# A change to a kernel

A Trainium2 kernel in Tile. Each change is traced through the code before it is run; then its result is given, and at the end why.

## The inputs

From the reference program:

~~~python
D_MODEL = 1024
BATCH = 1
SEQ = 1024
DEPTH = 1
DEC_BATCH = 8
DEC_SEQ = 1
PAST_LEN = 2048
PAGE_SIZE = 128
WINDOW = 128
ATT_BLOCK = 128
HEAD_DIM = 64
N_Q_HEADS = 8
N_KV_HEADS = 2
GQA_GROUP = N_Q_HEADS // N_KV_HEADS
ATT_WIDTH = N_Q_HEADS * HEAD_DIM
KV_WIDTH = N_KV_HEADS * HEAD_DIM
N_BUCKETS = 32
MAX_DISTANCE = WINDOW
M_HEADS = 4
M_DV = (D_MODEL // 2) // M_HEADS
M_DK = M_DV // 2
M_WIDTH = M_HEADS * M_DV
M_QK_WIDTH = M_HEADS * M_DK
MLSTM_CHUNK = 64
D_FF = -(-8 * D_MODEL // (3 * 256)) * 256
N_IN = ATT_WIDTH + 2 * KV_WIDTH + 2 * M_QK_WIDTH + 2 * M_WIDTH + 2 * M_HEADS + 2 * D_MODEL
EPS = 1e-6
NEG = -1e30
kernel_name = 'hybrid_swa_sink_mlstm_decoder_step'
_drawn_inputs = setup_inputs
def setup_inputs(seed: int = 0) -> dict:
    key = jax.random.key(seed)
    ks = jax.random.split(key, 24)
    f32 = jnp.float32
    def nrm(k, shape, scale):
        return scale * jax.random.normal(k, shape, f32)
    win_buf = min(WINDOW, PAST_LEN)
    b_if = jnp.stack([nrm(ks[9], (DEPTH, M_HEADS), 0.1),
                      jnp.linspace(3.0, 6.0, M_HEADS)[None, :] + nrm(ks[10], (DEPTH, M_HEADS), 0.1)], axis=1)
    return {
        'x_prompt': nrm(ks[0], (BATCH, SEQ, D_MODEL), 1.0),
        'x_sample': nrm(ks[1], (DEC_BATCH, DEC_SEQ, D_MODEL), 1.0),
        'cache_k_win': nrm(ks[2], (DEPTH, DEC_BATCH, win_buf, N_KV_HEADS, HEAD_DIM), 1.0),
        'cache_v_win': nrm(ks[3], (DEPTH, DEC_BATCH, win_buf, N_KV_HEADS, HEAD_DIM), 1.0),
        'state_mlstm_C': nrm(ks[4], (DEPTH, DEC_BATCH, M_HEADS, M_DV, M_DK), 0.1),
        'state_mlstm_n': nrm(ks[5], (DEPTH, DEC_BATCH, M_HEADS, M_DK), 0.1),
        'state_mlstm_m': nrm(ks[6], (DEPTH, DEC_BATCH, M_HEADS), 1.0),
        'rel_bias': nrm(ks[7], (N_BUCKETS, N_Q_HEADS), 0.1),
        'w_in': nrm(ks[8], (DEPTH, D_MODEL, N_IN), D_MODEL ** -0.5),
        'b_if': b_if,
        'sinks': nrm(ks[11], (DEPTH, N_Q_HEADS), 0.5),
        'g_attn_norm': 1.0 + nrm(ks[12], (DEPTH, D_MODEL), 0.05),
        'g_head': 1.0 + nrm(ks[13], (DEPTH, M_WIDTH), 0.05),
        'w_att_out': nrm(ks[14], (DEPTH, ATT_WIDTH, D_MODEL), ATT_WIDTH ** -0.5),
        'w_mlstm_out': nrm(ks[15], (DEPTH, M_WIDTH, D_MODEL), M_WIDTH ** -0.5),
        'w_out': nrm(ks[16], (DEPTH, D_MODEL, D_MODEL), D_MODEL ** -0.5),
        'g_ffn_norm': 1.0 + nrm(ks[17], (DEPTH, D_MODEL), 0.05),
        'w_gate': nrm(ks[18], (DEPTH, D_MODEL, D_FF), D_MODEL ** -0.5),
        'w_up': nrm(ks[19], (DEPTH, D_MODEL, D_FF), D_MODEL ** -0.5),
        'w_down': nrm(ks[20], (DEPTH, D_FF, D_MODEL), D_FF ** -0.5),
        'g_final': 1.0 + nrm(ks[21], (D_MODEL,), 0.05),
    }
def setup_inputs(seed=0):
    import zlib
    import numpy as np
    out = dict(_drawn_inputs(seed))
    spreads = {}
    factors = {'rel_bias': 7.089, 'sinks': 8.0, 'g_head': 3.493}
    for name, (base, spread) in spreads.items():
        noise = np.random.default_rng([zlib.crc32(name.encode()), seed]).standard_normal(out[name].shape)
        drawn = base * np.exp(spread * noise) if base else spread * noise
        out[name] = __import__('jax').numpy.asarray(drawn.astype(out[name].dtype))
    for name, factor in factors.items():
        out[name] = (out[name] * factor).astype(out[name].dtype)
    return out
~~~

## The kernel

This version passes the check below. Parts that the changes do not touch are left out, as marked.

~~~python
import itertools
import math
from contextlib import ExitStack
import numpy as np
import concourse.bass as bass
import concourse.tile as tile
from concourse import mybir
from concourse._compat import with_exitstack
F32 = mybir.dt.float32
F32R = mybir.dt.float32r
BF16 = mybir.dt.bfloat16
AF = mybir.ActivationFunctionType
# ... lines 13 to 16 left out
P = 128
D = 1024
NP = 1024
NS = 8
NT = NP + NS
CW = 344
NCH = 3
CHUNKS = (0, 344), (344, 688), (688, 1032)
KD = D // P
NB = NP // P
DFF = 2816
# ... lines 28 to 34 stand in the diff
MS = (11, 2, 6)
AS = (6, 4, 2, 1, 2, 1)
ROWS = 8
PER_M = 4.85
Z_OFF = [0, 1, 2, 2, 3, 4, 0]
LAST = (4, 5)
# ... lines 41 to 48 stand in the diff
IN_ORDER = (ET.PE, ET.SP, ET.Pool)
C_Q, C_K, C_V, C_MQ, C_MK, C_MV, C_O, C_I, C_GA, C_GM = (
    0, 512, 640, 768, 1024, 1280, 1792, 2304, 2312, 3336)
def _bucket(dist):
    n = np.maximum(dist, 0)
    nf = np.maximum(n, 1).astype(np.float32)
    big = 16 + (np.log(nf / np.float32(16)) / np.float32(math.log(8.0)) * np.float32(16)).astype(np.int32)
    return np.where(n < 16, n, np.minimum(big, 31))
# ... lines 57 to 73 left out
def decoder_step(ctx, tc, x_prompt, x_sample, cache_k, cache_v, st_c, st_n, st_m, rel_bias, w_in, b_if, sinks,
# ... lines 75 to 84 left out
    wp = ctx.enter_context(tc.tile_pool(name="wp", bufs=2))
# ... lines 86 to 90 left out
    dp = ctx.enter_context(tc.tile_pool(name="dp", bufs=1, space=DRAM))
    def U(name, dt=F32, shape=None):
        return up.tile(shape or [P, NT], dt, tag="u", name=name)
    def T(name, shape, dt=F32):
        return tp.tile(shape, dt, tag="t", name=name)
    def S(name, shape, bufs=None):
        return mp.tile(shape, F32, tag="s_" + name, name=name, **({"bufs": bufs} if bufs else {}))
    def ps_g(name):
        return pg.tile([P, 512], F32, tag="g", name=name)
    def ps_a(name):
        return pa.tile([P, 512], F32, tag="a", name=name)
    def ps_t(name):
        return pt.tile([P, 512], F32, tag="t", name=name)
# ... lines 104 to 117 left out
    gbc = U("gbc", shape=[P, D])
# ... lines 119 to 125 left out
    def x_load(t):
        xt = U(f"x{t}", shape=[P, D])
        sp.dma_start(xt[0:rows[t], :], x_tok[t])
        xs.append(xt)
    class Slice:
# ... lines 131 to 134 left out
        own = False
        def load(self):
            self.st = U("ws_" + self.name, shape=[P, 8 * P]) if self.own else wp.tile([P, 8 * P], F32, tag="ws", name="ws_" + self.name)
            for dst, src in self.srcs:
                sp.dma_start(dst(self.view(self.st)), src)
        def parts(self):
            if self.own:
                return [U(n + self.name, F32R, [P, 8 * P]) for n in ("wh_", "wl_")]
            return [wp.tile([P, 8 * P], F32R, tag=n, name=n + "_" + self.name) for n in ("wh", "wl")]
        def split(self):
            hi, lo = self.parts()
            n = self.nk * self.width
            m = 1 if n < 1024 else 2
            for i in range(m):
                ns = slice(i * n // m, (i + 1) * n // m)
                split(hi[:, ns], lo[:, ns], self.st[:, ns])
            self.w = self.view(hi), self.view(lo)
    class KeptSlice(Slice):
        def split(self):
            Slice.split(self)
# ... lines 155 to 157 left out
    class AgainSlice:
        own = False
        def __init__(self, first, tags):
            self.first, self.tags, self.name = first, tags, first.name + "b"
        def load(self):
            pass
        def split(self):
            t = [wp.tile([P, 8 * P], F32R, tag=tag, name=f"w{'hl'[q]}_{self.name}") for q, tag in enumerate(self.tags)]
# ... lines 166 to 171 left out
    def gemm(ps, w, rhs, cs, tick=None):
# ... lines 173 to 180 left out
        for k in range(n):
            hh, hl = rhs[k]
            passes = [(w[1], hh), (w[0], hl), (w[0], hh)]
            for i, (a, b) in enumerate(passes):
# ... lines 185 to 187 left out
    def split(hi, lo, src):
        act.activation(hi, src, AF.Copy)
        tt(dve, lo, src, hi.bitcast(F32), ALU.subtract)
# ... lines 191 to 198 left out
    class GateSlice(Slice):
        def __init__(self):
            Slice.__init__(self, "if", KD, [(whole, wi[:, C_I:C_I + 8].rearrange("(k p) c -> p k c", p=P))], width=8)
        def split(self):
            big, hi = self.parts()
            pool.memset(big.bitcast(F32), 0.0)
            split(hi[:, 0:64], hi[:, 64:128], self.st[:, 0:64])
            big = big.rearrange("p (k c) -> p k c", c=P)
            for q in range(4):
                pool.tensor_copy(big[:, :, 32 * q:32 * q + 4],
                                hi[:, 64 * (q // 2):64 * (q // 2) + 64].rearrange("p (k c) -> p k c", c=8)[:, :, 4 * (q % 2):4 * (q % 2) + 4].bitcast(F32))
# ... lines 210 to 214 left out
    class Side:
# ... lines 216 to 218 left out
            self.gens.extend(g)
        def step(self, n):
            while n > 0 and self.gens:
                try:
                    next(self.gens[0])
                    n -= 1
                except StopIteration:
                    self.gens.pop(0)
# ... lines 227 to 232 stand in the diff
        n = len(nc.cur_bb.bb.instructions)
# ... lines 234 to 239 stand in the diff
    def start(tiles):
        sl = [p[0] for t in tiles for p in t.prods]
        queue = [w for w in sl if not w.own]
        for t in range(4):
            x_load(t)
            if t == 0:
                sp.dma_start(gbc, g_attn[0].partition_broadcast(P))
        for i in range(FIRST):
            sl[i].load()
            x_load(4 + i)
        x_load(8)
        loads, splits = queue[2:], queue[2:]
# ... lines 252 to 265 left out
        sl[0].split()
        norm_c(2, v2)
        sl[1].split()
        loads.pop(0).load()
        loads.pop(0).load()
        side.add(skewed([(t,) for t in range(3, NB + 1)], [norm_a, norm_b, norm_t, norm_c], [0, 1, 2, 3]), small_loads())
        return sl, loads, splits
    def run(tiles, jobs, sl, loads, splits):
        last = {}
# ... lines 275 to 280 stand in the diff
                started.add(t)
                if tile_.before:
                    tile_.before()
            if tile_.pre:
                tile_.pre(c)
            rate = tile_.per / sum(len(rhs) for _, rhs in tile_.prods)
            def tick():
                acc[0] += rate
                if acc[0] >= 1.0 - 1e-9:
                    acc[0] -= 1.0
                    side.step(1)
            pss = []
            for i, (w, rhs) in enumerate(tile_.prods):
                if tile_.mm:
                    ps = tile_.mm(w, tick)
                else:
# ... lines 297 to 307 stand in the diff
                sl[n + 2].split()
            if n + 1 == START and not mark:
                mark.append(len(nc.cur_bb.bb.instructions))
    def call(f, *a):
        f(*a)
        yield
    def rstd(v):
        dve.tensor_scalar(v, v, 1.0 / D, EPS, op0=ALU.mult, op1=ALU.add)
        tt(pool, v, v, nhalf[0:v.shape[0], 0:v.shape[1]], ALU.pow)
# ... lines 317 to 319 left out
    tiles, jobs = [], []
# ... lines 321 to 331 left out
    def norm_t(t, _=None):
# ... lines 333 to 335 left out
        for g in range(2):
            tps = (ps_t if t % 2 else ps_a)(f"xT{t}_{g}")
# ... lines 338 to 342 left out
    def norm_c(t, vs):
        ts_ = slice(t * P, t * P + rows[t])
        for g in range(2):
            split(hhw[g][:, :, ts_], hlw[g][:, :, ts_], vs[g])
    gcol = kp.tile([P, 12], F32, name="gcol")
    def gcol_job():
        gps = ps_t("gps")
# ... lines 350 to 368 left out
    def gate_rows():
# ... lines 370 to 411 left out
        for j in range(2):
            for u in range(2):
                pool.dma_start(decc[64 * u:64 * u + 64, j, :], d_dec[2 * j + u:2 * j + u + 1, :].to_broadcast([64, 8]))
        yield
        cols = kp.tile([P, NB, 4, 4], F32, name="cols")
        for g in range(2):
            ps = ps_t(f"mc{g}")
            for j in range(4):
# ... lines 420 to 426 stand in the diff
        act.copy(gs, ps3[0:NS, 0:8])
        yield d_bm, decc, cols, gs, d_int
    hm = [U(f"hm{j}") for j in range(4)]
    cst_c = [kp.tile([P, P + 1], F32, name=f"cst{j}") for j in range(2)]
    ahead = {}
    def mlstm_z(c):
        if c in ahead:
            return ahead.pop(c)
# ... lines 435 to 443 left out
    def mlstm_w(c, st):
# ... lines 445 to 447 left out
        main_line(tt, dve, bmb, bmb, maskT.unsqueeze(1).to_broadcast([P, 4, P]), ALU.add)
        for hd in range(4):
            act.activation(bmb[:, hd, :], bmb[:, hd, :], AF.Exp, bias=col[:, 0, hd:hd + 1])
        if c > 0:
            for j in range(2):
                main_line(tt, dve, kq[:, 2 + j, :], kq[:, 2 + j, :], mq[j][:, t0], ALU.mult)
        return bmb, kq, col
    def mlstm_a(c, st):
# ... lines 456 to 460 left out
        for u in range(2):
            o = 64 * u
            sps = ps_a(f"ms{c}_{u}")
# ... lines 464 to 466 left out
        vps = ps_t(f"mvt{c}")
# ... lines 468 to 470 left out
        kps = ps_t(f"mkt{c}")
# ... lines 472 to 476 left out
    def mlstm_b(c, st):
        bmb, va, kq, kw, col = st
        num = T(f"num{c}", [P, 2, 2, P + 1])
        for u in range(2):
            yps = ps_a(f"my{c}_{u}")
# ... lines 482 to 489 left out
    def mlstm_u(c, st):
        num, va, kw, col = st
        ps = ps_a(f"mu{c}")
# ... lines 493 to 520 left out
    def mlstm_d(c, num):
        t0 = slice(c * P, (c + 1) * P)
        hps = ps_t(f"mh{c}")
# ... lines 524 to 527 left out
    def mlstm_state_out():
        for j in range(2):
            ps = ps_t(f"co{j}")
# ... lines 531 to 535 left out
    def mlstm_sample():
# ... lines 537 to 539 left out
        ps1 = ps_t("sp1")
# ... lines 541 to 544 left out
        ps2 = ps_t("sp2")
# ... lines 546 to 551 left out
        dg = dp.tile([2, NS, 4], F32, name="dg")
# ... lines 553 to 555 left out
        for i in range(2):
            pool.dma_start(dg[i], rows_out[3][:, 4 * i:4 * i + 4])
# ... lines 558 to 562 left out
        for i in range(2):
            pool.dma_start(g[:, i:i + 1], rep(dg[i].rearrange("b (h o) -> (b h) o", o=1), 1))
# ... lines 565 to 568 left out
        cc = U("scc", shape=[P, 1024])
        cc2 = U("scc2", shape=[P, 1024])
        t1 = U("st1", shape=[P, 1024])
# ... lines 572 to 579 left out
        main_line(tt, dve, w[:, 0:1], g[:, 2:3], g[:, 1:2], ALU.add)
# ... lines 581 to 586 left out
        main_line(lambda: dve.tensor_scalar(k, k, w[:, 2:3], None, op0=ALU.mult))
# ... lines 588 to 592 left out
        for i in range(2):
            t3 = t1.rearrange("p (v d) -> p v d", d=64)
            c3 = cs[i].rearrange("p (v d) -> p v d", d=64)
            tt(dve, t3, v[:, 16 * i:16 * i + 16].unsqueeze(2).to_broadcast(b3), k.unsqueeze(1).to_broadcast(b3), ALU.mult)
            dve.scalar_tensor_tensor(out=cs[i], in0=cs[i], scalar=w[:, 0:1], in1=t1, op0=ALU.mult, op1=ALU.add)
            sp.dma_start(so[:, i * 1024:(i + 1) * 1024], cs[i])
            yield
            tt(dve, t3, c3, q.unsqueeze(1).to_broadcast(b3), ALU.mult)
            dve.tensor_reduce(num[:, 16 * i:16 * i + 16], t3, axis=AX.X, op=ALU.add)
# ... lines 602 to 613 left out
        ps = ps_t("sps")
# ... lines 615 to 624 left out
        ps4 = ps_t("sph")
# ... lines 626 to 632 left out
    biasp = [U(f"bias{kv}", shape=[P, 4, 256]) for kv in range(2)]
# ... lines 634 to 658 left out
    def bias_tables():
# ... lines 660 to 663 left out
        ps = ps_t("bt")
# ... lines 665 to 675 left out
        ps2 = ps_t("bts")
# ... lines 677 to 679 left out
    vtok = U("vtok", shape=[P, NB, P])
# ... lines 681 to 691 left out
    def v_tokens():
        for g in range(2):
            ps = ps_t(f"vt{g}")
# ... lines 695 to 699 left out
        ps = ps_a("kt")
# ... lines 701 to 705 left out
    def q_parts(i, bp):
        z = T(f"az{i}_{bp}", [P, 2, 256], F32R)
        for kv in range(2):
            hs, ls = (slice(64 * o, 64 * o + 64) for o in (kv, 1 - kv))
            q = qT[i][hs, 2 * bp * P:(2 * bp + 2) * P]
            act.activation(z[hs, kv], q, AF.Copy)
            tt(dve, z[ls, kv], q, z[hs, kv].bitcast(F32), ALU.subtract)
        zq[i, bp] = z
    def attn_a(i, bp):
        prs = [T(f"ap{i}_{bp}_{kv}", [P, 2, 256]) for kv in range(2)]
        z = zq.pop((i, bp))
        pr = lambda n, nk: prs[n // 2][:, n % 2, 0:nk]
        mx = S("amx", [P, 4], 3)
        nks = [P if 2 * bp + u == 0 else 2 * P for u in range(2)]
        spss = [ps_a(f"as{i}_{bp}_{kv}") for kv in range(2)]
        for u in range(2):
            for kv in range(2):
                b, nk = 2 * bp + u, nks[u]
                out = spss[kv][:, u * 256:u * 256 + nk]
                ks_ = slice((b + 1) * P - nk, (b + 1) * P)
                pe.matmul(out, z[:, kv, u * P:(u + 1) * P], ka[kv][:, ks_], start=True, stop=False)
                pe.matmul(out, z[:, kv, u * P:(u + 1) * P], kl[kv][:, ks_], start=False, stop=True)
        for kv in range(2):
            for u in range(2):
# ... lines 730 to 737 stand in the diff
        v2 = lambda t: t.rearrange("p (kv u) -> p kv u", u=2)
        dve.scalar_tensor_tensor(out=v2(nm), in0=v2(mx), scalar=-1.0, in1=hv(nsink), op0=ALU.mult, op1=ALU.min)
        sm = S("asm", [P, 4], 3)
        es = S("aes", [P, 4], 3)
        tt(dve, v2(es), hv(sink), v2(nm), ALU.add)
        act.activation(es, es, AF.Exp)
        for n in range(4):
            nk = nks[n % 2]
            act.activation(pr(n, nk), pr(n, nk), AF.Exp, bias=nm[:, n:n + 1], accum_out=sm[:, n:n + 1])
# ... lines 747 to 752 left out
    def attn_c(i, bp, st):
        prs, nks = st
        pTs = []
        for u in range(2):
            nkb = nks[u] // P
            tps = ps_t(f"at{i}_{bp}_{u}")
# ... lines 759 to 762 left out
            pT = T(f"apt{i}_{bp}_{u}", [P, 512])
# ... lines 764 to 771 left out
    def attn_d(i, bp, st):
        pTs, nks = st
        yps = ps_a(f"ay{i}_{bp}")
        for u in range(2):
            b, nkb = 2 * bp + u, nks[u] // P
# ... lines 777 to 782 left out
        act.copy(yat[i][:, 2 * bp * P:(2 * bp + 2) * P], yps[:, 0:256])
# ... lines 784 to 799 left out
    def attn_sample():
        sc = slice(NP, NT)
        ks = U("ks", shape=[P, NS, P])
        vs = U("vs", shape=[P, NS, P])
        sp.dma_start(ks, cache_k[0].rearrange("b j k d -> j b (k d)"))
        sp.dma_start(vs, cache_v[0].rearrange("b j k d -> j b (k d)"))
        ps = ps_t("snew")
# ... lines 807 to 817 left out
        kst = U("kst", shape=[P, NS, P])
        for g in range(2):
            ps = ps_t(f"kst{g}")
# ... lines 821 to 832 left out
        ps = ps_t("ssT")
# ... lines 834 to 839 left out
        ps = ps_t("ss")
# ... lines 841 to 855 left out
        ps = ps_t("spt")
# ... lines 857 to 861 left out
        ps = ps_t("spv")
# ... lines 863 to 870 left out
    def plain(sl, dst, scale, per, before=None):
# ... lines 872 to 874 left out
        tiles.append(Tile([(sl, h)], evac, per, before))
    rows_out = []
    def rows_job():
# ... lines 878 to 881 left out
        main_line(lambda: rows_out.extend(next(g)))
        for c in range(AHEAD):
            ahead[c] = mlstm_z(c)
        yield
    tiles.append(Tile([(GateSlice(), h)], if_evac, 3))
# ... lines 887 to 892 left out
    def mlstm_start():
        main = skewed([(c,) for c in range(NB)], [mlstm_z, mlstm_a, mlstm_b, mlstm_u, mlstm_c, mlstm_d, mlstm_w], Z_OFF)
        side.add(among(main, mlstm_sample(), EVERY[0]), call(mlstm_state_out), call(k_parts), *[call(q_parts, 0, n) for n in range(LEAD)])
    def attn_start():
        side.drain()
        v_tokens()
        main = skewed([(i, bp) for i in range(4) for bp in range(4)], [attn_a, attn_c, attn_d], A_OFF)
# ... lines 900 to 907 left out
    def o_tile(j):
        def before():
# ... lines 910 to 920 left out
        return Tile([(w1(C_O + j * P, f"o{j}"), h)], evac, PER_A, before)
    tiles.extend(o_tile(j) for j in range(4))
    ym, ya, mixm, mixed = [], [], [None] * KD, []
    def pair_split(dst, src, gate=False):
        def pre(c):
# ... lines 926 to 928 left out
            for j in range(4):
                if gate and c:
                    main_line(lambda: act.activation(zo[j][:, cs], zo[j][:, cs], AF.Sigmoid))
                    head_gate(j, cs)
                split(dst[j][0][:, cs], dst[j][1][:, cs], src[j][:, cs])
        return pre
    def gm_tile(j):
        def before():
# ... lines 937 to 944 left out
        return Tile([(w1(C_GM + j * P, f"gm{j}"), h), (wcols(w_ml[0], 0, 4, j * P, f"wm{j}"), ym)], evac, 0, before, pair_split(ym, hm, True) if j == 0 else None)
    tiles.extend(gm_tile(j) for j in range(KD))
    def ga_tiles(j):
        sgs = []
        def before():
# ... lines 950 to 952 left out
        def evac_gate(c, ps):
            sgs.append(S("sg1", [P, CW], 3))
            act.activation(sgs[-1], ps[:, 0:CW], AF.Sigmoid)
        def evac_product(c, ps):
            cs = slice(c * CW, (c + 1) * CW)
            sg = sgs.pop(0)
            tt(dve, sg, ps[:, 0:CW], sg, ALU.mult)
            tt(dve, mixm[j][:, cs], mixm[j][:, cs], sg, ALU.add)
            if j == KD - 1 and c < 2:
                mix_split(0, 0, range(KD - 1) if c == 0 else [KD - 1])
        def evac(c, ps, ps2):
            evac_gate(c, ps)
# ... lines 965 to 971 stand in the diff
    X = {}
    XG = {}
    mixed = {}
    xr = {}
    ssq = {}
    pools = {}
    def V(name, dt=F32, shape=None):
        return pools["vp"].tile(shape or [P, 4, HB], dt, tag="v", name=name)
    def ps_d(name):
        return pools["pd"].tile([P, 2, 512], F32, tag="d", name=name)
    def cols_of(s, th):
        return slice(th * HT + s * HB, th * HT + (s + 1) * HB)
# ... lines 984 to 993 left out
    def residual():
        for k in range(KD):
            if k % 4 == 0:
                for s in range(2):
                    for th in range(2):
                        X[s, th, k // 4] = U(f"x1_{s}{th}{k // 4}", shape=[P, 4, HB])
            q, o = k // 2, k % 2 * P
            for b0, pieces in PIECES:
                tps = ps_t(f"xr{b0}_{k}")
                for j in range(4):
                    pe.transpose(tps[:, j * P:(j + 1) * P], xr[q, b0 + j][:, o:o + P], ident)
                for c, a, b in pieces:
                    act.copy(X[c % 2, c // 2, k // 4][:, k % 4, a - c * HB:b - c * HB], tps[:, a - b0 * P:b - b0 * P])
                yield
            tps = ps_t(f"xr{NB}_{k}")
            pe.transpose(tps[:, 0:NS], xr[q, NB][0:NS, o:o + P], ident[0:NS, 0:NS])
            act.copy(X[1, 1, k // 4][:, k % 4, HB - NS:HB], tps[:, 0:NS])
# ... lines 1011 to 1013 left out
    def mix_split(s, th, ks):
        for kh in range(2):
            for n in "hl":
                if (n, s, th, kh) not in mixed:
                    nm = f"m{n}{s}{th}{kh}"
                    mixed[n, s, th, kh] = U(nm, F32R, [P, 4, HB]) if (s, th) == (0, 0) else V(nm, F32R)
        for k in ks:
            hi, lo = (mixed[n, s, th, k // 4][:, k % 4, :] for n in "hl")
            split(hi, lo, mixm[k][:, cols_of(s, th)])
    def mix_rest():
        for th in range(2):
            for k in range(0, KD, 4):
                mix_split(1, th, range(k, k + 4))
                yield
    d_x1 = [dp.tile([P, NT], F32, name=f"d_x1_{j}") for j in range(KD)]
    def wo_start():
        early.close()
        banks.close()
# ... lines 1032 to 1037 stand in the diff
    kept = {}
    def wo_tile(s, j):
        if s == 0:
            w = kept[j] = KeptSlice(f"wo{j}", KD, [(whole, w_out[0][:, j * P:(j + 1) * P].rearrange("(k p) c -> p k c", p=P))])
        else:
            w = AgainSlice(kept[j], ("ws", "ws") if j in (0, 3, 5, 7) else ("wh", "wl"))
        def before():
            if s == 0 and j == 0:
                wo_start()
# ... lines 1047 to 1051 left out
            if j == 0:
                ssq[s] = T(f"ssq{s}", [P, 2, HB])
            if j % 4 == 0:
                for th in range(2):
                    XG[s, th, j // 4] = U(f"xg{s}{th}{j // 4}", shape=[P, 4, HB])
            if s == 0 and j == 7:
                UP[0].load_x()
                UP[0].load_y()
        def half(ps, w_, th, tick):
            for k in range(KD):
                hi, lo = (mixed[n, s, th, k // 4][:, k % 4, :] for n in "hl")
                for i, (a, b) in enumerate(((w_.w[1], hi), (w_.w[0], lo), (w_.w[0], hi))):
                    pe.matmul(ps[:, th, 0:HB], a[:, k, :], b, start=(k == 0 and i == 0), stop=(k == KD - 1 and i == 2))
                if k % 2:
                    tick(k)
        def add_half(ps, th):
            x = X[s, th, j // 4][:, j % 4, :]
            tt(dve, x, ps[:, th, 0:HB], x, ALU.add)
            q = ssq[s][:, th] if j == 0 else T(f"sq{s}{j}{th}", [P, HB])
# ... lines 1071 to 1074 left out
        def mm(w_, tick):
            ps = ps_d(f"wo{s}_{j}")
            for th in range(2):
                half(ps, w_, th, lambda k: tick())
# ... lines 1079 to 1089 left out
        def mm_last(w_, tick):
            pss = [ps_d(f"wo{s}_{j}{th}") for th in range(2)]
            half(pss[0], w_, 0, lambda k: None)
# ... lines 1093 to 1097 left out
            main_line(first)
            half(pss[1], w_, 1, lambda k: main_line(rr_sums, 1, 0) if k == 3 else None)
# ... lines 1100 to 1104 left out
        def after():
            if j % 4 == 3 and (s, j) != (1, KD - 1):
                x1_store(s, j // 4)
            if s == 1 and j in EARLY_OPS:
                main_line(UP[0].prep, *EARLY_OPS[j])
                main_line(prep_rest)
        if (s, j) == (1, KD - 1):
            return Tile([(w, [None] * KD)], evac_last, 6, before, None, mm_last, after)
        return Tile([(w, [None] * KD)], evac, 6, before, None, mm, after)
# ... lines 1114 to 1117 left out
    tiles.extend(wo_tile(s, j) for s in range(2) for j in range(KD))
    TB = {}
# ... lines 1120 to 1127 left out
    def rr_sums(s, th):
        ps = ps_t(f"rs{s}{th}")
        sums_, last_ = ssq[s]
        for i, (o, n) in enumerate(BLK):
            for q, t in enumerate((sums_[:, th], last_[th])):
# ... lines 1133 to 1137 left out
    def rr_diag(s, th):
        dg = T(f"dg{s}{th}", [P, HB])
        for i, (o, n) in enumerate(BLK):
            dve.tensor_scalar(dg[0:n, o:o + n], ident[0:n, 0:n], rr[s, th][0:n, i:i + 1], None, op0=ALU.mult)
        return dg
    def rr_rows(s, th, dg):
        ps = ps_t(f"rr{s}{th}")
        for o, n in BLK:
            pe.matmul(ps[:, o:o + n], ones[0:n, :], dg[0:n, o:o + n], start=True, stop=True)
        return ps
    def f_gen(s, th, kh, ps):
        x = XG[s, th, kh]
        tt(dve, x, x, ps[:, 0:HB].unsqueeze(1).to_broadcast([P, 4, HB]), ALU.mult)
    class Blocks:
        def __init__(self, s):
            self.s = s
            self.b11, self.b12, self.b21, self.b22 = XG[s, 0, 0], XG[s, 1, 0], XG[s, 0, 1], XG[s, 1, 1]
        def t1(self):
            tt(dve, self.b11, self.b12, self.b11, ALU.subtract)
        def t2(self):
            self.t2_ = V(f"t2_{self.s}")
            tt(dve, self.t2_, self.b22, self.b11, ALU.subtract)
        def t3(self):
            tt(dve, self.b12, self.b22, self.b12, ALU.subtract)
        def t4(self):
            tt(dve, self.b21, self.b21, self.t2_, ALU.subtract)
        def src(self, n):
            return (self.b11, None, self.b21, self.b11, self.b12, self.b22, self.b21)[n] if n != 1 else self.t2_
        def hi(self, n):
            mk = V if n in (0, 2, 1, 4) else (lambda a, dt: U(a, dt, [P, 4, HB]))
            t = mk(f"Th{n}_{self.s}", F32R)
            TB[self.s, n] = t, mk(f"Tl{n}_{self.s}", F32R)
            act.activation(t, self.src(n), AF.Copy)
        def lo(self, n):
            hi, lo = TB[self.s, n]
            tt(dve, lo, self.src(n), hi.bitcast(F32), ALU.subtract)
    def norm2(s):
# ... lines 1175 to 1181 left out
        rows_ = []
        for th in range(2):
            rows_.append(rr_rows(s, th, rr_diag(s, th)))
            yield
        B = Blocks(s)
        f = lambda th, kh: f_gen(s, th, kh, rows_[th])
        for steps in ((lambda: f(0, 0), lambda: B.hi(0), lambda: f(0, 1)), (lambda: B.hi(2), lambda: B.lo(0), lambda: f(1, 0)),
                      (lambda: B.lo(2), B.t1, lambda: f(1, 1)), (B.t2, lambda: B.hi(1), B.t3), (lambda: B.hi(4), lambda: B.lo(1), lambda: B.hi(3)),
                      (lambda: B.lo(4), lambda: B.hi(5), B.t4), (lambda: B.lo(3), lambda: B.hi(6)), (lambda: B.lo(5), lambda: B.lo(6))):
# ... lines 1191 to 1193 left out
    SEQ = (2, 1, 4, 3, None, 5, 6)
    pend = []
    class Visit:
        def __init__(self, name, nk, half):
            self.name, self.nk, self.half = name, nk, half
            self.ops, self.sums, self.box = {}, {}, {}
        def load_x(self):
            self.X = U(f"X{self.name}", shape=[P, 2 * self.nk * P])
            self.fill(self.X, 0)
        def load_y(self):
            if self.half:
                self.Y = U(f"Y{self.name}", shape=[P, 2 * self.nk * P])
            else:
                self.Y = wp.tile([P, 2 * self.nk * P], F32, tag="ws", name=f"Y{self.name}")
            self.fill(self.Y, 1)
# ... lines 1209 to 1215 left out
                self.sums[i] = T(f"S{i}{self.name}", [P, self.nk, P])
                tt(dve, self.sums[i], a, b, op)
            return self.sums[i]
        def prep(self, *ns):
            for n in ns:
                if n in (0, 2, 6):
                    src = self.blk(*{0: (0, 0), 2: (0, 1), 6: (1, 1)}[n])
                else:
# ... lines 1224 to 1230 stand in the diff
                self.ops[n] = o
        def view(self, t, sets):
            return t[:, sets[0]:sets[-1] + 1, 0:HB]
        def small(self, name, sets):
            return T(f"{name}{self.name}_{sets[0]}", [P, len(sets), HB])
        def product(self, n, sets):
            bank = "b" if n == 2 else "d" if n in (4, 6) else "a"
            first = n in (0, 2, 4)
# ... lines 1239 to 1241 left out
            for s in sets:
                for k in range(self.nk):
                    hi, lo = self.act(n, s, k)
                    for i, (a, b) in enumerate(((o[:, 1, k], hi), (o[:, 0, k], lo), (o[:, 0, k], hi))):
                        pe.matmul(ps[:, s, 0:HB], a, b, start=(first and k == 0 and i == 0), stop=(k == self.nk - 1 and i == 2),
                                  skip_group_check=not first)
    def prep_rest():
        while pend:
            lo, src, hi = pend.pop(0)
            tt(dve, lo, src, hi.bitcast(F32), ALU.subtract)
    class UpVisit(Visit):
# ... lines 1253 to 1255 left out
        def fill(self, t, kh):
            v = t.rearrange("p (w k c) -> p w k c", w=2, c=P)
            for i, w in enumerate((w_gate, w_up)):
# ... lines 1259 to 1263 left out
        def after(self, n, sets):
            box, now, later = self.box, [], []
            s0, s1 = sets[0], sets[-1] + 1
            get = lambda b: self.view(box[b], sets)
            if n == 0:
                box["p1"] = self.small("p1", sets)
                now.append(lambda: act.copy(box["p1"], get("a")))
            elif n == 2:
                box["s1"] = self.small("s1", sets)
                (later if sets == (0,) else now).extend([lambda: tt(dve, box["s1"], get("b"), box["p1"], ALU.add),
                                                         lambda: act.activation(box["s1"], box["s1"], AF.Silu)])
            elif n == 1:
                box["U2"] = self.small("U2", sets)
                now.append(lambda: act.copy(box["U2"], get("a")))
            elif n == 3:
                box["V"] = self.small("V", sets)
                now.append(lambda: act.copy(box["V"], get("a")))
                def c22():
                    if "uu" not in box:
                        box["uu"] = U(f"uu{self.m}", shape=[P, 2, 2, HB])
                    tt(dve, box["uu"][:, 1, s0:s1], get("d"), box["V"], ALU.add)
                later.append(c22)
            elif n == 5:
                box["s2"] = self.small("s2", sets)
                now.append(lambda: act.activation(box["s2"], get("a"), AF.Silu))
                later.append(lambda: tt(dve, box["uu"][:, 1, s0:s1], box["uu"][:, 1, s0:s1], box["s2"], ALU.mult))
            elif n == 6:
                u1 = box["uu"][:, 0, s0:s1]
                now.append(lambda: tt(dve, u1, get("d"), box["U2"], ALU.add))
                later.append(lambda: tt(dve, u1, u1, box["s1"], ALU.mult))
            return now, later
# ... lines 1295 to 1302 left out
    class DownVisit(Visit):
# ... lines 1304 to 1306 left out
        def load_x(self):
            pass
        def load_y(self):
            t = wp.tile([P, 4 * self.nk * P], F32, tag="ws", name=f"Y{self.name}")
            self.XY = t.rearrange("p (e k c) -> p e k c", e=2, c=2 * P)
            src = w_down[0][2 * self.i0 * P:2 * (self.i0 + self.nk) * P, 2 * self.q * P:2 * (self.q + 1) * P]
            for e in range(2):
                sp.dma_start(self.XY[:, e], src.rearrange("(k e p) c -> e p k c", e=2, p=P)[e])
        def blk(self, r, c):
            return self.XY[:, c, :, r * P:(r + 1) * P]
        def act(self, n, s, k):
            return tuple(t[:, s * HB:(s + 1) * HB] for t in TA[self.i0 + k, n])
        def after(self, n, sets):
            box, now, later = self.box, [], []
# ... lines 1321 to 1323 left out
            if n == 0:
                now.append(lambda: add(0, 0, get("a")))
            elif n == 2:
                now.append(lambda: add(0, 0, get("b")))
            elif n == 1:
                box["U2"] = self.small("U2", sets)
                now.append(lambda: act.copy(box["U2"], get("a")))
                later.append(lambda: add(1, 0, box["U2"]))
            elif n == 3:
                box["V"] = self.small("V", sets)
                now.append(lambda: act.copy(box["V"], get("a")))
                later.append(lambda: add(1, 1, box["V"]))
                later.append(lambda: add(1, 1, get("d")))
            elif n == 5:
                now.append(lambda: add(0, 1, get("a")))
            elif n == 6:
                now.append(lambda: add(1, 0, get("d")))
            return now, later
    d_t = [dp.tile([2, P, 7, HT], F32, name=f"d_t{i}") for i in range(NPAIR)]
    d_u = {m: dp.tile([2, P, NT], F32, name=f"d_u{m}") for m in range(2 * NPAIR, NM)}
    class Pair:
        def __init__(self, i, e, o):
            self.i, self.e, self.o = i, e.flat(), o.flat()
        def new(self, name, shape, mk=V, dt=F32R):
            return mk(f"{name}_{self.i}", dt, shape)
# ... lines 1349 to 1382 left out
    class KeptPair(Pair):
        def s0(self):
            self.t12 = self.new("t12", [P, 2, HT], V, F32)
            tt(dve, self.t12[:, 0], self.e[:, 1], self.e[:, 0], ALU.subtract)
            tt(dve, self.t12[:, 1], self.o[:, 1], self.t12[:, 0], ALU.subtract)
        def parts(self, name, src, a, b):
            hi, lo = self.new("h" + name, [P, 2, HT]), self.new("l" + name, [P, 2, HT])
            act.activation(hi, src, AF.Copy)
            TA[self.i, a] = hi[:, 0], lo[:, 0]
            TA[self.i, b] = hi[:, 1], lo[:, 1]
            return lambda: tt(dve, lo, src, hi.bitcast(F32), ALU.subtract)
        def s1(self):
            l12 = self.parts("12", self.t12, 3, 1)
            self.t34 = self.new("t34", [P, 2, HT], V, F32)
# ... lines 1397 to 1403 left out
        def s2(self):
            self.rest.append(self.parts("o", self.o, 2, 5))
            self.rest.pop(0)()
        def s3(self):
            self.rest.append(self.parts("34", self.t34, 4, 6))
            self.rest.pop(0)()
        def s4(self):
            self.rest.pop(0)()
        def s5(self):
            pass
    def u_split(v):
        flat = v.box["uu"].rearrange("p a b c -> p (a b c)")
        hi = V(f"uh{v.m}", F32R, [P, NT])
        def a():
            act.activation(hi, flat, AF.Copy)
            pool.dma_start(d_u[v.m][0], hi.bitcast(F32))
        def b():
            tt(dve, flat.bitcast(F32R), flat, hi.bitcast(F32), ALU.subtract)
            pool.dma_start(d_u[v.m][1], flat.bitcast(F32))
        return a, b
    def x1_load(j, mk):
        x1[j] = mk(f"x1_{j}", F32, [P, NT])
        sp.dma_start(x1[j], d_x1[j])
    TILES = [[(k, n) for n in (0, 2, 1, 4, 3, 5, 6) for k in SETS[g] if k != KEPT] for g in range(len(SETS))]
    HOME = ["V" * 7, "U" * 11 + "V" * 3, "V" * 13 + "U", "U" * 10 + "V" * 4, "V" * 12 + "U" * 2]
    def t_load(g, a, b):
        for i in range(a, min(b, len(TILES[g]))):
            p, n = TILES[g][i]
            t = (V if HOME[g][i] == "V" else U)(f"ta{p}_{n}", F32R, [P, 2, HT])
            sp.dma_start(t.bitcast(F32), d_t[p][:, :, POS[n], :].rearrange("q p c -> p q c"))
            TA[p, n] = t[:, 0], t[:, 1]
    UP = [UpVisit(m) for m in range(NM)]
    DOWN = [DownVisit(g, q) for g in range(len(SETS)) for q in range(KD // 2)]
    VL = UP + DOWN
    tail = [wcols(w_down[0], 2 * NPAIR * P, 2, g * 512, f"wl{g}", 512) for g in range(2)]
    for t in tail:
        t.own = True
    tail_u = []
    def tail_load():
        for m in range(2 * NPAIR, NM):
            t = [V(f"tu{q}{m}", F32R, [P, NT]) for q in range(2)]
# ... lines 1445 to 1447 left out
    def ml(f, *a):
        return lambda: main_line(f, *a)
    def hooks_of(i):
        hk = {j: [] for j in range(-1, 7)}
        v = VL[i]
        hk[0].append(ml(v.prep, 6))
        if i + 1 < len(VL):
            for j, n in zip(range(1, 7), (0, 2, 1, 4, 3, 5)):
                hk[j].append(ml(VL[i + 1].prep, n))
        else:
            hk[1].append(ml(prep_rest))
        if i + 2 < len(VL):
            hk[1].append(VL[i + 2].load_y)
            hk[5].insert(0, VL[i + 2].load_x)
        if i < NM - 2 and i % 2 == 0 and i >= 2 or i == NM - 1:
            def start(i=i):
                p = (KeptPair if i == NM - 1 else Pair)((i - 2) // 2, VL[(i - 2) // 2 * 2], VL[(i - 2) // 2 * 2 + 1])
                main_line(p.s0)
                for j, s in zip(range(2, 7), (p.s1, p.s2, p.s3, p.s4, p.s5)):
                    hk[j].append(ml(s))
            hk[1].append(start)
        if i in (NM + 1, NM + 2):
            def start(i=i):
                a, b = u_split(VL[i - 3])
                hk[2].append(ml(a))
                hk[3].append(ml(b))
            hk[1].append(start)
        if i == NM - 2:
            hk[2].append(lambda: t_load(0, 0, 2))
            hk[5].append(lambda: t_load(0, 2, 4))
            hk[6].append(lambda: t_load(0, 4, 6))
        if i == NM - 1:
            hk[0].append(lambda: (t_load(0, 6, 7), x1_load(0, V), x1_load(1, V)))
            hk[5].append(lambda: x1_load(2, U))
# ... lines 1482 to 1493 stand in the diff
        if i == len(VL) - 2:
            hk[1].extend([lambda: tail[0].load(), lambda: tail[1].load()])
        if i == len(VL) - 1:
            hk[0].append(ml(tail[0].split))
            hk[1].append(ml(tail[1].split))
        return hk
    def feed_forward():
        side.drain()
        dg, rows_ = [], []
        B = Blocks(1)
        hk = {j: [] for j in range(-1, 7)}
        def hook(i, *f):
# ... lines 1506 to 1518 stand in the diff
        later = []
        def step(v, n, sets, hk_, first):
# ... lines 1521 to 1529 stand in the diff
                for g in later:
                    main_line(g)
                later[:] = lag
                for g in now:
                    main_line(g)
        for idx, (v, sets, own, nxt, hk) in enumerate(items):
            if hk is None:
# ... lines 1537 to 1545 stand in the diff
                else:
                    step(v, n, sets, hk[j], idx == 0)
        for g in later:
            main_line(g)
        for j in range(KD):
            assert x1[j] is not None
    jobs.extend((t, c) for c in range(NCH) for t in range(FIRST))
    jobs.extend((t, c) for t in range(FIRST, len(tiles)) for c in range(1 if tiles[t].mm else NCH))
    for t in tiles[2:FIRST]:
        t.prods[0][0].own = True
# ... lines 1556 to 1560 left out
    gf = U("gf", shape=[P, D])
# ... lines 1562 to 1564 left out
    def fin_half(t, g):
        n = rows[t]
        if g == 0:
            fin[t] = U(f"yo{t}", shape=[P, D]), sq.tile([P, 3], F32, tag="fss", name=f"fss{t}", bufs=3), [], len(fin)
        ot, ss, pss, pos = fin[t]
        ps = (ps_a, ps_t)[pos % 2](f"yt{t}_{g}")
# ... lines 1571 to 1580 left out
    def fin_out(t):
        n = rows[t]
        ot, ss, pss, pos = fin[t]
        dve.scalar_tensor_tensor(out=ot[0:n, 0:512], in0=pss[0][0:n, :], scalar=ss[0:n, 2:3], in1=gf[0:n, 0:512],
                                 op0=ALU.mult, op1=ALU.mult)
        act.activation(ot[0:n, 512:D], pss[1][0:n, :], AF.Copy, scale=ss[0:n, 2:3])
        tt(pool, ot[0:n, 512:D], ot[0:n, 512:D], gf[0:n, 512:D], ALU.mult)
        sp.dma_start(y_tok[t], ot[0:n, :])
    def fin_gain(t, g):
        n = rows[t]
        ot, ss, pss, pos = fin[t]
        gs = slice(g * 512, (g + 1) * 512)
        tt(dve, ot[0:n, gs], pss[g][0:n, :], gf[0:n, gs], ALU.mult)
    def fin_last(t):
        n = rows[t]
        ot, ss, pss, pos = fin[t]
        dst = y_tok[t].rearrange("t (g d) -> g t d", g=2)
        dve.tensor_scalar(ot[0:n, 0:512], ot[0:n, 0:512], ss[0:n, 2:3], None, op0=ALU.mult)
# ... lines 1599 to 1608 stand in the diff
            yield
# ... lines 1610 to 1616 stand in the diff
        hi, lo = tail[j // 4].w
        js = slice((j % 4) * P, (j % 4 + 1) * P)
        ps = ps_g(f"fl{j}_{a}")
        gemm(ps, (hi[:, :, js], lo[:, :, js]), tail_u, cs)
        tt(dve, x1[j][:, cs], ps[:, 0:wid], x1[j][:, cs], ALU.add)
    def fl_tail():
        for a, wid, toks in ((0, 512, (0, 1, 2, 3)), (768, 264, (8, 6, 7)), (512, 256, LAST)):
            for j in range(KD):
# ... lines 1625 to 1634 left out
        main_line(last_rows, *toks)
# ... lines 1636 to 1649 left out
    for n, i in enumerate(nc.cur_bb.bb.instructions):
# ... lines 1651 to 1663 left out
def kernel(**inputs):
# ... lines 1665 to 1673 left out
    for name in _INS:
        a = _np.ascontiguousarray(inputs[name])
        arrays[f"in_{name}_dram"] = a
        args.append(nc.dram_tensor(f"in_{name}_dram", a.shape, _mybir.dt.from_np(a.dtype), kind="ExternalInput").ap())
    for i, (shape, dtype) in enumerate(_OUTS):
        dt = _mybir.dt.from_np(_np.dtype(dtype))
        args.append(nc.dram_tensor(f"out_{i}_dram", shape, dt, kind="ExternalOutput").ap())
# ... lines 1681 to 1684 left out
~~~

## The check

Each version is built for the chip and then run in the instruction-level simulator with its race detector on. The run must end, and the outputs must be finite and agree with the reference within bounds. A version can fail by a data race, a semaphore race, a deadlock, NaN or inf, wrong values, a read of memory that it has not written, or a refusal by the build. The simulator fills memory that was never written with NaN and refuses most reads of bytes that still belong to an earlier tile. Tile gives a tile its slot at its first write; tiles of one tag take their slots in the order in which the code first writes them, while other ready work may be reordered; a deadlock over slots is found when the kernel is built.

## Change 1, to the kernel above

~~~diff
--- before.py
+++ after.py
@@ -28,7 +28,7 @@
 NEG = -1e30
 EPS = 1e-6
 NM = DFF // P
-EARLY_OPS = {3: (1,), 4: (5, 0), 5: (2,), 6: (4, 3, 6)}
+EARLY_OPS = {3: (1,), 4: (5, 0), 5: (2, 4), 6: (3, 6)}
 HB = 258
 HT = NT // 2
 FIRST = 4
@@ -41,8 +41,8 @@
 WARM = (22, 3, 3, 4)
 START = 4
 PER_A = 2.7
-AHEAD = 1
-LEAD = 1
+AHEAD = 2
+LEAD = 3
 A_OFF = [0, 2, 3]
 EVERY = (2, 2)
 ET = mybir.EngineType
@@ -227,6 +227,7 @@
         def drain(self):
             self.step(1 << 30)
     side = Side()
+    late = []
     mark = []
     line = set()
     def main_line(f, *a):
@@ -234,6 +235,7 @@
         f(*a)
         line.update(range(n, len(nc.cur_bb.bb.instructions)))
     class Tile:
+        last_first = False
         def __init__(self, prods, evac, per=0.0, before=None, pre=None, mm=None, after=None):
             self.prods, self.evac, self.per, self.before, self.pre, self.mm, self.after = prods, evac, per, before, pre, mm, after
     acc = [0.0]
@@ -275,6 +277,10 @@
         for n, (t, c) in enumerate(jobs):
             last[t] = n
         started = set()
+        def next_split():
+            main_line(splits.pop(0).split)
+            if loads:
+                loads.pop(0).load()
         for n, (t, c) in enumerate(jobs):
             tile_ = tiles[t]
             if t not in started:
@@ -297,11 +303,11 @@
                     ps = ps_g(f"{w.name}_{c}")
                     gemm(ps, w.w, rhs, slice(*CHUNKS[c]), tick)
                 pss.append(ps)
-                if last[t] == n and splits and not w.own:
-                    main_line(splits.pop(0).split)
-                    if loads:
-                        loads.pop(0).load()
+                if last[t] == n and splits and not w.own and not tile_.last_first:
+                    next_split()
             main_line(tile_.evac, c, *pss)
+            if last[t] == n and tile_.last_first:
+                late.append(next_split)
             if tile_.after:
                 tile_.after()
             if n + 2 < FIRST and len(sl) > FIRST and not mark:
@@ -420,7 +426,7 @@
                 pe.transpose(ps[:, j * P:(j + 1) * P], rw[:, (4 * g + j) * P:(4 * g + j + 1) * P], ident)
             for j in range(4):
                 dve.tensor_copy(cols[:, 4 * g + j], ps[:, j * P:(j + 1) * P].rearrange("p (q r) -> p q r", r=32)[:, :, 0:4])
-        ps3 = ps_t("sp3")
+        ps3 = ps_a("sp3")
         pe.transpose(ps3[0:NS, 0:4], igr[0:4, NP:NT], ident[0:4, 0:4])
         pe.transpose(ps3[0:NS, 4:8], lfr[0:4, NP:NT], ident[0:4, 0:4])
         gs = kp.tile([NS, 8], F32, name="gs")
@@ -730,8 +736,8 @@
                 n, nk = 2 * kv + u, nks[u]
                 dve.tensor_tensor_reduce(out=pr(n, nk), in0=spss[kv][:, u * 256:u * 256 + nk], in1=biasp[kv][:, i, 256 - nk:256],
                                          scale=1.0, scalar=NEG, op0=ALU.add, op1=ALU.max, accum_out=mx[:, n:n + 1])
-        n = 4 * i + bp + LEAD
-        if n < 16:
+        n = 4 * i + bp + 1
+        if LEAD <= n < 16:
             q_parts(n // 4, n % 4)
         nm = S("anm", [P, 4], 3)
         hv = lambda t: t.rearrange("p (kv i) -> p kv i", i=4)[:, :, i:i + 1].to_broadcast([P, 2, 2])
@@ -965,7 +971,9 @@
             evac_product(c, ps2)
         prods = (w1(C_GA + j * P, f"ga{j}"), h), (att_slice(j), ya)
         if j == KD - 1:
-            return Tile([prods[0]], evac_gate, 0, before), Tile([prods[1]], evac_product, 0)
+            two = Tile([prods[0]], evac_gate, 0, before), Tile([prods[1]], evac_product, 0)
+            two[1].last_first = True
+            return two
         return Tile(list(prods), evac, 0, before, pair_split(ya, yat) if j == 0 else None),
     for j in range(KD):
         tiles.extend(ga_tiles(j))
@@ -1032,6 +1040,7 @@
         pools["vp"] = ctx.enter_context(tc.tile_pool(name="vp", bufs=18, side="right", reuse_waits="tile"))
         pools["pd"] = stage3.enter_context(tc.tile_pool(name="pd", bufs=3, space=PSUM, reuse_waits="tile"))
         main_line(mix_split, 0, 1, range(KD))
+        late.pop()()
         res = residual()
         side.add(itertools.islice(res, 6), mix_rest(), res)
     stage3 = ExitStack()
@@ -1224,7 +1233,7 @@
                     src = self.weight_sum({1: 2, 3: 1, 4: 3, 5: 4}[n])
                 nm, sh = f"op{n}{self.name}", [P, 2, self.nk, P]
                 tag = {0: "wh", 4: "wh", 2: "wl", 3: "wl"}.get(n)
-                o = wp.tile(sh, F32R, tag=tag, name=nm) if tag else U(nm, F32R, sh)
+                o = V(nm, F32R, sh) if self.half and n in (3, 4) else wp.tile(sh, F32R, tag=tag, name=nm) if tag else U(nm, F32R, sh)
                 act.activation(o[:, 0], src, AF.Copy)
                 prep_rest()
                 pend.append((o[:, 1], src, o[:, 0]))
@@ -1482,12 +1491,12 @@
             hk[6].append(lambda: x1_load(3, U))
         if i >= NM:
             g, q = divmod(i - NM, 4)
-            if g == 0 and 0 < q < 3:
-                hk[0].append(lambda: x1_load(2 * q + 2, U))
-                hk[3].append(lambda: x1_load(2 * q + 3, U))
+            if g == 0 and q < 2:
+                hk[0].append(lambda: x1_load(2 * q + 4, U))
+                hk[3].append(lambda: x1_load(2 * q + 5, U))
             if g + 1 < len(SETS):
-                for j, a in {0: ((2, 0), (4, 1), (6, 2)), 1: ((1, 3), (3, 4), (4, 5), (6, 6)),
-                             2: ((1, 7), (2, 8), (4, 9), (6, 10)), 3: ((1, 11), (2, 12), (3, 13))}[q]:
+                for j, a in {0: ((2, 0), (5, 1)), 1: ((1, 2), (4, 3), (6, 4)), 2: ((1, 5), (2, 6), (4, 7), (5, 8), (6, 9)),
+                             3: ((1, 10), (2, 11), (3, 12), (4, 13))}[q]:
                     hk[j].append(lambda a=a: t_load(g + 1, a, a + 1))
         if i == len(VL) - 3:
             hk[5].append(tail_load)
@@ -1506,13 +1515,15 @@
             hk[i].extend(ml(g) for g in f)
         f = lambda th, kh: f_gen(1, th, kh, rows_[th])
         main_line(lambda: dg.append(rr_diag(1, 0)))
+        UP[1].load_x()
         hook(-1, lambda: rows_.append(rr_rows(1, 0, dg[0])), lambda: rr_sums(1, 1), lambda: x1_store(1, 1))
-        hook(0, lambda: f(0, 0), lambda: B.hi(0), lambda: dg.append(rr_diag(1, 1)), lambda: f(0, 1), lambda: B.hi(2), lambda: B.lo(0), lambda: B.lo(2))
-        hk[0].append(lambda: (UP[1].load_x(), UP[1].load_y()))
-        hook(1, lambda: rows_.append(rr_rows(1, 1, dg[1])), lambda: f(1, 0), B.t1, lambda: f(1, 1), B.t2)
-        hook(3, lambda: B.hi(3), B.t3)
-        hook(5, lambda: B.hi(1), lambda: B.hi(4), lambda: B.lo(1), lambda: B.lo(4), lambda: B.lo(3))
-        hook(6, lambda: UP[1].prep(0), prep_rest, lambda: B.hi(5), B.t4, lambda: B.lo(5), lambda: B.hi(6), lambda: B.lo(6))
+        hk[-1].append(UP[1].load_y)
+        hook(0, lambda: f(0, 0), lambda: B.hi(0), lambda: f(0, 1), lambda: B.hi(2), lambda: dg.append(rr_diag(1, 1)), lambda: B.lo(0), lambda: B.lo(2))
+        hook(1, lambda: rows_.append(rr_rows(1, 1, dg[1])))
+        hook(3, lambda: f(1, 0), B.t1, lambda: UP[1].prep(0), prep_rest, lambda: f(1, 1))
+        hook(6, B.t2, B.t3)
+        more = [(0, (lambda: B.hi(1), lambda: B.hi(4), lambda: B.lo(1))), (1, (lambda: B.hi(3), lambda: B.lo(4), lambda: B.lo(3))),
+                (2, (lambda: B.hi(5), lambda: B.lo(5), B.t4)), (3, (lambda: B.hi(6), lambda: B.lo(6)))]
         items = [(UP[0], (0,), True, None, hk)]
         for i, v in enumerate(VL):
             items.append((v, (1,) if i == 0 else (0, 1), i == 0, VL[i + 1] if i + 1 < len(VL) else None, None))
@@ -1521,9 +1532,9 @@
             v.product(n, sets)
             now, lag = v.after(n, sets)
             if first:
-                for g in now + later:
+                for g in now + (lag if n == 3 else []) + later:
                     main_line(g)
-                later[:] = lag
+                later[:] = lag if n != 3 else []
             for h in hk_:
                 h()
             if not first:
@@ -1537,9 +1548,11 @@
                 hk = hooks_of(idx - 1)
                 if idx == 1:
                     hk[0], hk[1] = hk[0][1:], hk[1][1:]
+                    for j, g in more:
+                        hk[j][:0] = [ml(x) for x in g]
             if own:
                 step(v, 0, sets, hk[-1], idx == 0)
-            for j, n in enumerate(SEQ):
+            for j, n in enumerate(SEQ if idx != 1 else (2, None, 1, 4, 3, 5, 6)):
                 if n is None:
                     if nxt:
                         step(nxt, 0, (0, 1), hk[j], idx == 0)
@@ -1599,10 +1612,10 @@
         act.activation(ot[0:n, 512:D], ot[0:n, 512:D], AF.Copy, scale=ss[0:n, 2:3])
         sp.dma_start(dst[0], ot[0:n, 0:512])
         act.dma_start(dst[1], ot[0:n, 512:D])
-    late = []
+    held = []
     def fin_late():
-        if late:
-            fin_out(late.pop())
+        if held:
+            fin_out(held.pop())
     def finish(toks):
         for t in toks:
             fin_half(t, 0)
@@ -1610,7 +1623,7 @@
             fin_half(t, 1)
             fin_stat(t)
             fin_late()
-            late.append(t)
+            held.append(t)
             yield
     def fl_job(j, a, wid):
         cs = slice(a, a + wid)
~~~

### Trace

1. Hunks in order.
- `EARLY_OPS`: op 4 of `UP[0]` moves from wo step 6 to step 5; op 3 stays in step 6.
- `AHEAD` 1 to 2, `LEAD` 1 to 3: early `mlstm_z` and `q_parts`, tag "t" tiles.
- `late`, `last_first`, `next_split`: one weight split (tags "wh", "wl") and one load (SP) are deferred.
- `ps3`: from `ps_t` to `ps_a`, PSUM.
- `attn_a`: index of the next `q_parts`.
- Last `ga` tile: flag set; `wo_start`: `late.pop()()`.
- `prep`: ops 3 and 4 of a `half` visit go to the "v" tag.
- `hooks_of`: times of `x1_load` and `t_load`.
- `feed_forward`: hooks, `more`, the early `c22`, another product order for `idx == 1`.
- `late` in the finish becomes `held`.

2. `q_parts`. The start makes blocks 0, 1, 2. In `attn_a`, `n = 4 * i + bp + 1`, guarded by `LEAD <= n < 16`. Block 0 gives n=1, skipped; block 1 gives 2, skipped; block 2 gives 3, made; block 14 gives 15, made; block 15 gives 16, skipped. Each `zq.pop((i, bp))` finds its key exactly once. Are the source columns written? Block 2 reads `qT[0]` columns 512 to 767, after `k_parts` and `q_parts(0, 0)` in the side queue, so later than a read that already existed. The q tile's evacuation is not printed, so the chunk boundary at 688 stays slightly open. Tiles of tag "t": three z plus two `prs` in block 0, fewer z afterwards, against six `prs` with two z and two `pT`, then with one z and four `pT`, in the steady state. No new peak there.

3. `mlstm_z(1)` ahead. `ahead[c]` is filled for 0 and 1 and popped by `if c in ahead`. `mlstm_w(1)` still does the multiply by `mq` at its old time. The body of `mlstm_z` is left out; `rows_out` is filled before the loop.

4. `ps3` has the same [P, 512] F32 shape; both transposes write before `act.copy(gs, ...)` reads. No engine or dtype changes.

5. Deferred split. The lead in `splits` is two slices, so the last tile with `att_slice(7)` would pop `wo1`; it now appends `next_split`. The next job is wo(0,0), whose `before` calls `wo_start`, which pops it. `wo1` is thus split before its first matmul, and wo(0,0) itself pops `wo2`. Count and order are preserved. `early.close()` runs before it, but `Slice.parts` takes its tiles from `wp`, entered in `ctx`. The list has one entry and one pop; the finish now uses `held`, so the names do not mix.

6. V ops: legal shape? [P, 2, 4, 128] F32R is 4096 bytes against 4*258*4 = 4128 of a V tile. ACT and DVE write SBUF, PE reads it. Which visits have `half` is left out; `UP[0]` must be among them for this to have its purpose.

7. V slots during wo s=1, 18 in total. `mixed` of s=1 holds 8, `Th/Tl` 0, 2, 1, 4 of s=0 hold 8, giving 16; `t2_0` is 17 and op4 18. Op3 in step 6 needs `t2_0` gone. Its last reader is `t4` in `norm2(0)`, side work printed before the tail of that generator. It is ready without op3, so the slot frees.

8. V slots in `feed_forward`. After wo(1,7) the 8 `mixed` tiles go. Live: 8 of s=0, op3 and op4 of `UP[0]`: 10. Hook 0 adds `Th0, Tl0, Th2, Tl2`: 14. Hook 6 adds `t2_1`: 15. In `more`, j=0: `Th1`, `Th4`, `Tl1`: 18. At j=1, `B.lo(4)` first writes `Tl4`: 19. Does this close a cycle? op4 frees only after product 4, which reads `Tl4`; op3 frees after product 3, later on PE. Only `t2_1` can go; its readers are `hi(1)`, `lo(1)` and `t4`, and `B.t4` is traced at j=2, behind `lo(4)`. So `t4` must pass `lo(4)` on DVE.

9. Can it pass? `t4` reads `b21` and `t2_1`, with `hi(2)` and `lo(2)` done in hook 0; it takes no slot and depends on nothing after `lo(4)`. `IN_ORDER = (ET.PE, ET.SP, ET.Pool)` leaves out DVE, and ready work may be reordered, so on that list `t4` issues while `lo(4)` lacks a slot. The use of `line` in lines 1651 to 1663 is left out; if it chains main-line DVE work, the build would find a deadlock. The printed lines do not show such a chain.

10. Data order in `feed_forward`. Hook 0 scales `b11`, takes hi 0, scales `b21`, takes hi 2, then both lo parts. Hook 3 scales `b12`, then `t1` overwrites `b11` after `lo(0)`; then `b22`. Hook 6 does `t2`, then `t3`. After that hi/lo 1, 4, 3, 5 read their final sources; `t4` follows `lo(2)` and precedes `hi(6)`. In the new order (2, None, 1, 4, 3, 5, 6), product 1 at j=2 needs lo(1) from j=0; 4 at j=3 needs lo(4) from j=1; 3 at j=4 needs j=1; 5 at j=5 needs j=2; 6 at j=6 needs j=3. All are written before being read.

11. `UP[1]` product 0 at j=1 reads op 0, prepared with `prep_rest` in hook 3, after `load_x` and `load_y`. The slices `hk[0][1:]` and `hk[1][1:]` drop `prep(6)` of `UP[0]` and `prep(0)` of `UP[1]`, both done; `more` is inserted afterwards, so nothing of it is dropped. On tag "wh", op4's absence leaves a second slot for `UP[1]` op 0.

12. PSUM. Tag "d" has three tiles of two banks. In `idx == 1`: a, b, the next visit's a; then product 4 needs a fourth, and b is free once the immediate `s1` add for sets (1,) has read it. The Trainium skill's PSUM page says a start clears bits over a whole bank and quadrant; each box is its own tile, so product 1 still accumulates on its own a.

13. Early `c22`. At n=3 in the first item it follows the copy of V and precedes product 6, reading d after product 4 only. `later[:]` is emptied at n=3, so it does not run twice. The lagging `s1` multiply of the first item runs at the step of product 0, before `box["s1"]` is replaced at n=2.

14. `UP[1].load_x()` now precedes `x1_store(1, 1)`. Could SP wait for a slot that the store frees? The "u" count is left out; about 15 tiles are live, and the down phase needs more (11 for set 1, six `x1`, and ops). This closes as probable.

15. Down loads. `x1_load` gives 4, 5 at q=0 and 6, 7 at q=1: each once. `t_load` indices: 0, 1; 2 to 4; 5 to 9; 10 to 13: fourteen, each later than before. Product 0 of the next group at q=3, j=4 needs only entries 0 and 1. V and U pressure falls, except U at q=0, 4 instead of 3, after the UP phase frees twelve.

16. Weighing. No data, value or bank fault was found. The riskiest access is the first write of `Tl4_1`, the nineteenth V tile; it closes by `t4` being free on DVE, since `IN_ORDER` omits that engine. The remaining doubt is a build-time deadlock there if unseen lines chain the main line. The forecast is a pass, with deadlock as the alternative.

Verdict before the run: it passes the check (chance of passing: 66 in 100).

### Result

The version deadlocked.

~~~text
DeadlockException: Deadlock detected!
Tile Tl4_1_7944 (needed by I-7978, InstTensorTensor from kernel.py::105) is waiting for a slot of tag 'v' of pool 'vp' (bufs=18); all of that tag's slots are held by Th0_0_7281, Th0_1_7811, Th1_0_7334, Th1_1_7940, Th2_0_7306, Th2_1_7815, Th4_0_7344, Th4_1_7943, Tl0_0_7282, Tl0_1_7812, Tl1_0_7335, Tl1_1_7941, Tl2_0_7307, Tl2_1_7816, Tl4_0_7345, op3f0_7675, op4f0_7612, t2_1_7907.
If the tiles on a line above must be live at the same time, raise bufs= for their tag or give some of them another tag.
  line 1694, in kernel: with _tile.TileContext(nc) as tc:
~~~

## Trying a fix

Steps 8 and 9 found it: `Tl4_1` is the nineteenth tile against bufs=18. `t2_1_7907` is the one holder that could go, but its last reader `B.t4` is traced at j=2, behind `B.lo(4)`; unseen ordering likely keeps it there. `B.t4` must come first.

~~~diff
--- before.py
+++ after.py
@@ -1523,6 +1523,6 @@
         hook(3, lambda: f(1, 0), B.t1, lambda: UP[1].prep(0), prep_rest, lambda: f(1, 1))
         hook(6, B.t2, B.t3)
-        more = [(0, (lambda: B.hi(1), lambda: B.hi(4), lambda: B.lo(1))), (1, (lambda: B.hi(3), lambda: B.lo(4), lambda: B.lo(3))),
-                (2, (lambda: B.hi(5), lambda: B.lo(5), B.t4)), (3, (lambda: B.hi(6), lambda: B.lo(6)))]
+        more = [(0, (lambda: B.hi(1), lambda: B.hi(4), lambda: B.lo(1))), (1, (lambda: B.hi(3), B.t4, lambda: B.lo(4), lambda: B.lo(3))),
+                (2, (lambda: B.hi(5), lambda: B.lo(5))), (3, (lambda: B.hi(6), lambda: B.lo(6)))]
         items = [(UP[0], (0,), True, None, hk)]
         for i, v in enumerate(VL):
~~~

`t4` then follows `lo(1)` and `lo(2)`, frees `t2_1`, and `Tl4_1` takes its slot: exactly 18. It still precedes `hi(6)`, the next reader of `b21`, so values hold. Open risk: if later visits are also `half`, their op 3 and op 4 compete with the 16 Th/Tl tiles and the Pair tiles for the same tag; a second deadlock could then show. A pass is likelier. Chance of passing: 73 in 100.

The patched version passed the check.

The run confirms that `B.t4` ahead of `B.lo(4)` returns the slot in time; it does not explain why DVE kept the old order, since the lines that could show it, 1651 to 1663 with their use of `line` and `IN_ORDER`, are left out, and the patched version was not run on a chip. The patch cures the fault. It gives up the later place of `B.t4`, now traced before the lo parts 4, 3 and 5, and leaves no spare "v" slot at that write. The deadlock that the forecast feared, a guess at which visits are `half`, did not come.

## Why change 1 failed

The deciding rule is the slot count in the message together with the order that the build must keep, here likely the traced order, by an ordering in left-out lines: a slot returns only after its tile's last accessor. Before the change ops 3 and 4 lay in "wl" and "wh", so the sixteen Th/Tl tiles and `t2_1` made 17, one below the limit, and the late `B.t4` did no harm.

On a chip. The build stops while the instructions are being ordered, so no program exists and nothing reaches a chip.

The trace in hindsight. Step 8 counted correctly and reached "`Tl4`: 19". Step 9 then dismissed it, because `IN_ORDER = (ET.PE, ET.SP, ET.Pool)` omits DVE. A list of engines forced into order does not show that another engine's later instruction will be issued while an earlier one lacks a slot. Step 16 repeated this as the closing line.

Step 6 left open whether `UP[0]` is a half visit; `op3f0` and `op4f0` among the "v" holders settle it. Step 7's similar count for s=0 caused no failure, and the patched version leaves those lines as they were. Step 14's "about 15" was an estimate, not a count. Step 15's "each later than before" is false for entry 0 of `t_load`, which stays at q=0, j=2 before and after the change; the other thirteen do move later. The same step's claim that U pressure rises at q=0 alone is false as well: at q=1, steps j=0 to 2, one more U tile has been loaded than before the change. Neither slip has a part in the failure.

To carry over. When a change moves tiles into a tag of fixed `bufs`, count the live tiles in traced order at each first write. If the count exceeds `bufs` and the only slot that could return waits for an instruction traced later, ready work may still be reordered, but treat a deadlock as likely until the order that the build must keep, any ordering in left-out lines included, is known to let the later instruction go first.
